# A change to a kernel

A Trainium2 kernel in Tile for eight cores. Each change is traced through the code before it is run; then its result is given, and at the end why.

## The inputs

From the reference program:

~~~python
D_MODEL = 1024
BATCH = 1
SEQ = 256
DEPTH = 2
HEAD_DIM = 64
MIX_WIDTH = D_MODEL
DIFF_WIDTH = MIX_WIDTH // 2
MOBA_WIDTH = MIX_WIDTH - DIFF_WIDTH
DIFF_HEADS = DIFF_WIDTH // (2 * HEAD_DIM)
DIFF_V_DIM = 2 * HEAD_DIM
MOBA_HEADS = MOBA_WIDTH // HEAD_DIM
PROJ_WIDTH = 3 * DIFF_WIDTH + 3 * MOBA_WIDTH
N_BIAS_HEADS = DIFF_HEADS + MOBA_HEADS
D_FF = ((8 * D_MODEL // 3 + 127) // 128) * 128
CONV_WIDTH = 3
DIFF_Q_BLOCK = 128
MOBA_BLOCK = 256
MOBA_TOPK = 3
MOBA_Q_CHUNK = 64
REL_BUCKETS = 32
REL_MAX_EXACT = REL_BUCKETS // 2
REL_MAX_DISTANCE = 1024
NORM_EPS = 1e-6
kernel_name = "hymba_diffattn_moba_convffn_trunk"
_drawn_inputs = setup_float32
def setup_float32(seed: int = 0) -> dict:
    key = jax.random.key(0)
    ks = jax.random.split(key, 14)
    f32 = jnp.float32
    nrm = lambda k, s: jax.random.normal(k, s, f32)
    resid = (2 * DEPTH) ** -0.5
    return {
        'x': nrm(ks[0], (BATCH, SEQ, D_MODEL)),
        'ln_attn_g': 1.0 + 0.02 * nrm(ks[1], (DEPTH, D_MODEL)),
        'w_in': nrm(ks[2], (DEPTH, D_MODEL, PROJ_WIDTH)) * D_MODEL ** -0.5,
        'qk_norm_g': 1.0 + 0.02 * nrm(ks[3], (DEPTH, 4, HEAD_DIM)),
        'diff_lambda': 0.1 * nrm(ks[4], (DEPTH, 4, HEAD_DIM)),
        'diff_subln_g': 1.0 + 0.02 * nrm(ks[5], (DEPTH, DIFF_V_DIM)),
        'w_out': nrm(ks[6], (DEPTH, MIX_WIDTH, D_MODEL)) * MIX_WIDTH ** -0.5 * resid,
        'ln_ffn_g': 1.0 + 0.02 * nrm(ks[7], (DEPTH, D_MODEL)),
        'w_up': nrm(ks[8], (DEPTH, D_MODEL, 2 * D_FF)) * D_MODEL ** -0.5,
        'conv_w': nrm(ks[9], (DEPTH, CONV_WIDTH, 2 * D_FF)) * CONV_WIDTH ** -0.5,
        'conv_b': 0.02 * nrm(ks[10], (DEPTH, 2 * D_FF)),
        'w_down': nrm(ks[11], (DEPTH, D_FF, D_MODEL)) * D_FF ** -0.5 * resid,
        'rel_bias': 0.5 * nrm(ks[12], (REL_BUCKETS, N_BIAS_HEADS)),
    }
def setup_float32(seed=0):
    import zlib
    import numpy as np
    out = dict(_drawn_inputs(seed))
    spreads = {}
    factors = {'ln_attn_g': 4.034,
     'qk_norm_g': 5.848,
     'diff_subln_g': 7.175,
     'ln_ffn_g': 4.862,
     'conv_b': 4.899}
    for name, (base, spread) in spreads.items():
        noise = np.random.default_rng([zlib.crc32(name.encode()), seed]).standard_normal(out[name].shape)
        drawn = base * np.exp(spread * noise) if base else spread * noise
        out[name] = __import__('jax').numpy.asarray(drawn.astype(out[name].dtype))
    for name, factor in factors.items():
        out[name] = (out[name] * factor).astype(out[name].dtype)
    return out
def setup_inputs():
    return {k: jnp.asarray(v).astype(jnp.bfloat16) for k, v in setup_float32(0).items()}
~~~

## The kernel

This version passes the check below.

~~~python
import math
import numpy as np
import ml_dtypes
import concourse.bass as bass
import concourse.tile as tile
from concourse import mybir
BF = mybir.dt.bfloat16
FP = mybir.dt.float16
F32 = mybir.dt.float32
AF = mybir.ActivationFunctionType
OP = mybir.AluOpType
AX = mybir.AxisListType
EPS = 1e-6
NEG = -1.0e30
MT = [(0, 128), (128, 128), (256, 96)]
def input_shard_spec():
    c8 = ("core_a", "core_b", "hbm")
    return {"w_out": (None, None, c8), "w_down": (None, c8, None)}
def _bucket(n):
    n = np.maximum(n, 0)
    nf = np.maximum(n, 16).astype(np.float32)
    large = 16 + (np.log(nf / np.float32(16)) / np.float32(math.log(1024 / 16)) * np.float32(16)).astype(np.int32)
    large = np.minimum(large, 31)
    return np.where(n < 16, n, large)
def _consts():
    c = np.zeros((128, 640), np.float32)
    c[:, 0:128] = np.eye(128)
    c[0:64, 128:192] = 1.0 / 64
    c[64:128, 192:256] = 1.0 / 64
    c[:, 256:384] = 1.0 / 1024
    c[:, 384:512] = 1.0 / 128
    c[:, 512:640] = np.fliplr(np.eye(128))
    e = np.zeros((33, 384), np.float32)
    for j in range(384):
        dist = 255 - j
        if dist >= 0:
            e[int(_bucket(np.array([dist]))[0]), j] = 1.0
        else:
            e[32, j] = NEG
    f = np.zeros((2, 128, 264), np.float32)
    f[0, :, 0:256] = 1.0
    f[1, :, 0:64] = 1.0
    f[1, :, 192:256] = 1.0
    f[0, :, 256], f[0, :, 257], f[0, :, 258] = 1.0, -0.5, 0.0
    f[1, :, 256], f[1, :, 257], f[1, :, 258] = 0.0, 0.0, 1.0
    return c.astype(ml_dtypes.bfloat16), e.astype(ml_dtypes.bfloat16), f.astype(ml_dtypes.bfloat16)
def kernel(tc, ins, outs):
    nc = tc.nc
    x_in, w_in, w_out, w_up, w_down = ins["x"], ins["w_in"], ins["w_out"], ins["w_up"], ins["w_down"]
    out = outs[0]
    V, A, T, G = nc.vector, nc.scalar, nc.tensor, nc.gpsimd
    np_c, np_e, np_f = _consts()
    c_dram = nc.inline_tensor(np_c, "consts_a")
    e_dram = nc.inline_tensor(np_e, "consts_e")
    f_dram = nc.inline_tensor(np_f, "consts_f")
    pid = nc.sync.partition_id()
    c4 = pid % 4
    g4 = pid // 4
    cbase = c4 * 128 + g4 * 1536
    apid = nc.scalar.partition_id()
    ac4, ag4 = apid % 4, apid // 4
    gpid = nc.gpsimd.partition_id()
    gg4 = gpid // 4
    scr = nc.dram_tensor("bias_scr", [2, 384], BF)
    LAM0 = [0.8 - 0.6 * math.exp(-0.3 * i) for i in range(2)]
    with tc.sbuf_pool(name="sb", bufs=1) as P, tc.psum_pool(name="ps", bufs=7) as PS, tc.psum_pool(name="pw", bufs=1) as PW, tc.sbuf_pool(name="wk", bufs=2) as W:
        A.preload_act_table_set("natural_log_exp_and_others")
        def ps(shape, dtype=F32):
            return PS.tile(shape, dtype, name="ps", tag="ps")
        def wt(shape, dtype, name):
            return W.tile(shape, dtype, name=name, tag=name)
        def bc(ap, axis, n):
            shp = list(ap.shape)
            if axis == 1:
                return ap.rearrange("p (o t) -> p o t", o=1).to_broadcast([shp[0], n, shp[1]])
            return ap.rearrange("p (t o) -> p t o", o=1).to_broadcast([shp[0], shp[1], n])
        D, DA, DG = nc.sync.dma_start, nc.scalar.dma_start, nc.gpsimd.dma_start
        xtok = P.tile([128, 2, 1024], BF, name="xtok")
        xsl = P.tile([128, 2, 128], BF, name="xsl")
        win = [P.tile([128, 3, 8, 128], BF, name=f"win{l}") for l in range(2)]
        wo = [P.tile([128, 8, 128], BF, name=f"wo{l}") for l in range(2)]
        wup = [P.tile([128, 8, 2, 352], BF, name=f"wup{l}") for l in range(2)]
        wdn = [P.tile([128, 3, 1024], BF, name=f"wdn{l}") for l in range(2)]
        cst = P.tile([128, 640], BF, name="cst")
        fcs = P.tile([128, 264], BF, name="fcs")
        rows = P.tile([8, 128], BF, name="rows")
        rowg = P.tile([16, 128], BF, name="rowg")
        rows2 = P.tile([6, 128], BF, name="rows2")
        lamr = P.tile([128, 2, 4, 64], BF, name="lamr")
        esel = P.tile([33, 384], BF, name="esel")
        relb = P.tile([32, 4], BF, name="relb")
        cw = P.tile([16, 352], BF, name="cw")
        cb = P.tile([128, 2, 2, 352], BF, name="cb")
        bsel = P.tile([33, 2], BF, name="bsel")
        bias = P.tile([128, 2, 256], BF, name="bias")
        ident, blk64, on1k, on128, flip = (cst[:, 128 * i:128 * i + 128] for i in range(5))
        def load_win(l, s):
            return D(out=win[l][:, s], in_=w_in[l, :, bass.ds(cbase + 512 * s, 128)].rearrange("(t p) c -> p t c", p=128))
        def load_wo(l):
            return D(out=wo[l][:], in_=w_out[l].rearrange("(t p) c -> p t c", p=128))
        def load_up(l, g, hf):
            return D(out=wup[l][:, 4 * hf:4 * hf + 4, g, :], in_=w_up[l, 512 * hf:512 * hf + 512, bass.ds(pid * 352 + 2816 * g, 352)].rearrange("(t p) c -> p t c", p=128))
        def load_dn(l, t):
            o, n = MT[t]
            return D(out=wdn[l][0:n, t, :], in_=w_down[l, o:o + n])
        V.memset(cw[:], 0.0)
        V.memset(bsel[32:33, :], 1.0)
        epsb = P.tile([128, 1], F32, name="epsb")
        V.memset(epsb[:], EPS)
        eps2 = P.tile([128, 1], F32, name="eps2")
        V.memset(eps2[:], EPS * EPS)
        epsf = P.tile([128, 128], F32, name="epsf")
        V.memset(epsf[:], EPS)
        eps8 = P.tile([128, 2, 128], BF, name="eps8")
        V.tensor_copy(eps8[:, 0, :], epsf[:])
        V.tensor_tensor(eps8[:, 1, :], epsf[:], eps8[:, 0, :], op=OP.subtract)
        one8 = P.tile([128, 128], BF, name="one8")
        V.memset(one8[:], 1.0)
        G.memset(cb[:], 0.0)
        ub = [P.tile([128, 2, 258], FP, name=f"ub{t}") for t in range(3)]
        for t in range(3):
            V.memset(ub[t][:, :, 0:2], 0.0)
        D(out=xtok[:, 0], in_=x_in[0, 0:128])
        D(out=cst[:], in_=c_dram[:, :])
        D(out=rowg[:], in_=ins["ln_attn_g"].rearrange("l (k p) -> (l k) p", p=128))
        DA(out=relb[:, 0:1], in_=ins["rel_bias"][:, bass.ds(ac4, 1)])
        DA(out=relb[:, 1:3], in_=ins["rel_bias"][:, bass.ds(ac4 * 2 + 4, 2)])
        DA(out=fcs[:], in_=f_dram[bass.ds(ag4, 1)].rearrange("o p f -> (o p) f"))
        DA(out=esel[:], in_=e_dram[:, :])
        D(out=xtok[:, 1], in_=x_in[0, 128:256])
        for s in (1, 0):
            load_win(0, s)
        for d in range(2):
            DG(out=rows[:, 64 * d:64 * d + 64], in_=ins["qk_norm_g"].rearrange("l i d -> (l i) d"))
        for g in range(2):
            DG(out=cw[8 * g:8 * g + 6, :], in_=ins["conv_w"][:, :, bass.ds(gpid * 352 + 2816 * g, 352)].rearrange("l j c -> (l j) c"))
        DG(out=lamr[:], in_=ins["diff_lambda"][:, :, :].partition_broadcast(128))
        DG(out=rows2[4:6, :], in_=ins["diff_subln_g"][:, :])
        DG(out=xsl[:], in_=x_in[0, :, bass.ds(gpid * 128, 128)].rearrange("(a p) c -> p a c", p=128))
        DG(out=rows2[0:2, :], in_=ins["ln_attn_g"][:, bass.ds(gpid * 128, 128)])
        DG(out=rows2[2:4, :], in_=ins["ln_ffn_g"][:, bass.ds(gpid * 128, 128)])
        for g in range(2):
            DG(out=cb[0:1, :, g, :], in_=ins["conv_b"][:, bass.ds(gpid * 352 + 2816 * g, 352)].rearrange("(o l) c -> o l c", o=1))
        yT = [[P.tile([128, 8, 128], FP, name=f"yT{l}{a}") for a in range(2)] for l in range(2)]
        x2T = [[P.tile([128, 8, 128], BF, name=f"x2T{l}{a}") for a in range(2)] for l in range(2)]
        st2 = [[P.tile([128, 128], BF, name=f"st2{l}{a}") for a in range(2)] for l in range(2)]
        rb = [[P.tile([128, 8, 128], BF, name=f"rb{l}{a}") for a in range(2)] for l in range(2)]
        x3T = [P.tile([128, 8, 128], BF, name=f"x3T{a}") for a in range(2)]
        st3 = [P.tile([128, 128], BF, name=f"st3{a}") for a in range(2)]
        oall = [P.tile([128, 1024], BF, name=f"oall{a}") for a in range(2)]
        for t in sum(st2, []) + st3:
            G.memset(t[:], 0.0)
        stats = sum(st2, []) + st3
        shared = sum(yT, []) + sum(x2T, []) + sum(st2, []) + sum(rb, []) + x3T + st3 + oall
        idf = P.tile([128, 128], FP, name="idf")
        gA = P.tile([128, 16], F32, name="gA")
        gT = P.tile([128, 48], F32, name="gT")
        flg = P.tile([128, 8], F32, name="flg")
        fd, nh, fm = flg[:, 0:1], flg[:, 1:2], flg[:, 2:3]
        gqk = P.tile([128, 2], F32, name="gqk")
        cf = P.tile([128, 2], F32, name="cf")
        subg = P.tile([128, 2], F32, name="subg")
        dg = P.tile([128, 2, 2, 3, 3, 128], BF, name="dg")
        cwT = P.tile([128, 3, 16], F32, name="cwT")
        vmask = fcs[:, 0:256].rearrange("p (m e) -> p m e", m=2)
        kn = [P.tile([128, 256], FP, name=f"kn{l}") for l in range(2)]
        vm = [P.tile([128, 2, 2, 128], FP, name=f"vm{l}") for l in range(2)]
        xg0 = [P.tile([128, 8, 128], FP, name=f"xg0{a}") for a in range(2)]
        gate_on = {}
        def hold(name, ins_):
            gate_on[name] = ins_.ins
        def after(dma, name):
            tc.add_manual_dep(dma.ins, gate_on[name].name, mybir.DependencyInfo(mybir.DependencyClass.Sync, mybir.DependencyReason.DATA), reason="load pacing")
        ET = mybir.EngineType
        with tc.collective(replica_groups=[list(range(8))], shared_outs=[t[0:8] if t in stats else t[:] for t in shared], sems=len(shared)) as cc:
            sems = list(cc.sems)
            def exchange(dst, src, pattern, rearr=False):
                s = sems.pop(0)
                if rearr:
                    n = cc.remote_dma_broadcast_einops(dst, src, remote_sem=s, rearrange=pattern)
                else:
                    n = cc.remote_dma_broadcast_einops(dst, src, remote_sem=s, repeat=pattern)
                cc.wait_inc(s, n, acquire=[dst])
            def warm(n):
                for _ in range(n):
                    pw = PW.tile([128, 512], F32, name="pw", tag="pw")
                    T.matmul(pw[:], lhsT=ident, rhs=cst[:, 0:512], start=True, stop=True)
            def setup_bias():
                V.tensor_copy(idf[:], ident)
                tr = ps([128, 16], BF)
                T.transpose(tr[:], rowg[:], ident[0:16, 0:16])
                V.tensor_copy(gA[:], tr[:])
                V.tensor_copy(flg[:], fcs[:, 256:264])
                bt = P.tile([32, 2], F32, name="bt")
                V.tensor_scalar(bt[:], relb[:, 1:3], flg[0:32, 2:3], None, op0=OP.mult)
                for i in range(2):
                    V.scalar_tensor_tensor(bsel[0:32, i:i + 1], relb[:, 0:1], flg[0:32, 0:1], bt[:, i:i + 1], op0=OP.mult, op1=OP.add)
                bv = ps([2, 384])
                T.matmul(bv[:], lhsT=bsel[:], rhs=esel[:], start=True, stop=True)
                bvs = P.tile([2, 384], BF, name="bvs")
                V.tensor_copy(bvs[:], bv[:])
                D(out=scr[:, :], in_=bvs[:])
                load_win(0, 2)
                s_ap = scr[:, :]
                D(out=bias[:], in_=bass.AP(s_ap.tensor, s_ap.offset, [[1, 128], [384, 2], [1, 256]]))
            def setup_qk():
                trb = ps([128, 8], BF)
                T.transpose(trb[:], rows[:], ident[0:8, 0:8])
                V.tensor_copy(gT[:, 0:8], trb[:])
                yield 0.2
                gg = P.tile([128, 4], F32, name="gg")
                for i in range(4):
                    V.scalar_tensor_tensor(gg[:, i:i + 1], gT[:, 2 * i:2 * i + 1], 0.125, gT[:, 2 * i + 1:2 * i + 2], op0=OP.mult, op1=OP.mult)
                for l in range(2):
                    V.tensor_scalar(gg[:, 2 * l + 1:2 * l + 2], gg[:, 2 * l + 1:2 * l + 2], fm, None, op0=OP.mult)
                    V.scalar_tensor_tensor(gqk[:, l:l + 1], gg[:, 2 * l:2 * l + 1], fd, gg[:, 2 * l + 1:2 * l + 2], op0=OP.mult, op1=OP.add)
            def setup_lam():
                lp = P.tile([128, 2, 2, 64], F32, name="lp")
                V.tensor_tensor(lp[:], lamr[:, :, 0::2, :], lamr[:, :, 1::2, :], op=OP.mult)
                yield 0.4
                ls = P.tile([128, 4], F32, name="ls")
                V.tensor_reduce(ls[:], lp[:].rearrange("p l i d -> p (l i) d"), axis=AX.X, op=OP.add)
                yield 0.4
                le = P.tile([128, 4], F32, name="le")
                A.activation(le[:], ls[:], AF.Exp)
                yield 0.3
                for l in range(2):
                    V.scalar_tensor_tensor(cf[:, l:l + 1], le[:, 2 * l + 1:2 * l + 2], -LAM0[l], le[:, 2 * l:2 * l + 1], op0=OP.add, op1=OP.subtract)
                    V.scalar_tensor_tensor(cf[:, l:l + 1], cf[:, l:l + 1], fd, fm, op0=OP.mult, op1=OP.add)
            def setup_out():
                trb = ps([128, 6], BF)
                T.transpose(trb[:], rows2[:], ident[0:6, 0:6])
                V.tensor_copy(gT[:, 32:38], trb[:])
                yield 0.2
                for l in range(2):
                    V.tensor_scalar(subg[:, l:l + 1], gT[:, 36 + l:37 + l], 1.0 - LAM0[l], None, op0=OP.mult)
                    V.scalar_tensor_tensor(subg[:, l:l + 1], subg[:, l:l + 1], fd, fm, op0=OP.mult, op1=OP.add)
            def setup_conv():
                for t, (o, n) in enumerate(MT):
                    tr2 = ps([128, 16], BF)
                    T.transpose(tr2[0:n, :], cw[:, o:o + n], ident[0:16, 0:16])
                    V.tensor_copy(cwT[0:n, t, :], tr2[0:n, :])
            def conv_diag(l, t):
                o, n = MT[t]
                for g in range(2):
                    for j in range(3):
                        c = 8 * g + 3 * l + j
                        V.tensor_scalar(dg[0:n, l, g, t, j, 0:n], ident[0:n, 0:n], cwT[0:n, t, c:c + 1], None, op0=OP.mult)
                    yield 0.4
            def norm_in(a):
                htok = wt([128, 1024], FP, f"htok{a}")
                ssq = wt([128, 1], F32, f"ssq{a}")
                A.activation(htok[:], xtok[:, a, :], AF.Square, accum_out=ssq[:])
                lnx = wt([128, 1], F32, f"lnx{a}")
                A.activation(lnx[:], ssq[:], AF.Ln, scale=1.0 / 1024, bias=epsb[:])
                rx = wt([128, 1], F32, f"rx{a}")
                A.activation(rx[:], lnx[:], AF.Exp, scale=-0.5)
                yield 1.8
                V.tensor_scalar(htok[:], xtok[:, a, :], rx[:], None, op0=OP.mult)
                yield 0.4
                for hf in range(2):
                    tp = ps([128, 4, 128], FP)
                    for k in range(4):
                        T.transpose(tp[:, k, :], htok[:, (4 * hf + k) * 128:(4 * hf + k + 1) * 128], idf[:])
                    V.tensor_tensor(xg0[a][:, 4 * hf:4 * hf + 4, :], tp[:], bc(gA[:, 4 * hf:4 * hf + 4], 2, 128), op=OP.mult)
                    yield 0.6
            def attn(l, a):
                nk = a + 1
                tok = slice(128 * a, 128 * a + 128)
                wi = win[l]
                xT = xg0[a] if l == 0 else x3T[a]
                pkq = ps([128, 2, 128])
                for i, s in enumerate((1, 0)):
                    for k in range(8):
                        mm = T.matmul(pkq[:, i, :], lhsT=wi[:, s, k, :], rhs=xT[:, k, :], start=k == 0, stop=k == 7)
                        if i == 0 and k == 0:
                            hold(f"attn{l}{a}", mm)
                yield 2.5 if l == 0 and a == 0 else 0.9
                ksq = wt([128, 2, 128], FP if l == 0 else BF, f"ksq{l}{a}")
                A.activation(ksq[:], pkq[:], AF.Square)
                pv = ps([128, 128])
                for k in range(8):
                    T.matmul(pv[:], lhsT=xT[:, k, :], rhs=wi[:, 2, k, :], start=k == 0, stop=k == 7)
                yield 0.5
                pn_ = ps([128, 2, 128])
                if l:
                    mt = ps([128, 1])
                    mm = T.matmul(mt[:], lhsT=st3[a][:], rhs=one8[:, 0:1], start=True, stop=True)
                    hold(f"stat3{a}", mm)
                    for i in range(2):
                        T.matmul(pn_[:], lhsT=eps8[:, i, :], rhs=bc(st3[a][:], 1, 2), start=i == 0, stop=False)
                T.matmul(pn_[:], lhsT=blk64, rhs=ksq[:], start=l == 0, stop=True)
                if l == 0:
                    V.tensor_tensor(vm[l][:, a], bc(pv[:], 1, 2), vmask, op=OP.mult)
                yield 0.3
                rkq = wt([128, 2, 128], F32, f"rkq{a}")
                A.activation(rkq[:], pn_[:], AF.Ln, bias=(eps2 if l else epsb)[:])
                if l:
                    rt = wt([128, 2], F32, f"rt{a}")
                    A.activation(rt[:, 0:1], mt[:], AF.Ln, bias=epsb[:])
                yield 0.6
                A.activation(rkq[:], rkq[:], AF.Exp, scale=-0.5)
                if l:
                    A.activation(rt[:, 1:2], rt[:, 0:1], AF.Exp, scale=-0.5)
                yield 0.55
                V.tensor_tensor(kn[l][:, tok], pkq[:, 0, :], rkq[:, 0, :], op=OP.mult)
                qn = wt([128, 128], FP, f"qn{a}")
                V.scalar_tensor_tensor(qn[:], pkq[:, 1, :], gqk[:, l:l + 1], rkq[:, 1, :], op0=OP.mult, op1=OP.mult)
                scs = []
                for m in range(2):
                    sc = ps([128, 128 * nk])
                    T.matmul(sc[:], lhsT=flip, rhs=bias[:, m, 128 * (1 - a):256], start=True, stop=False)
                    scs.append(sc)
                yield 0.6
                for m in range(2):
                    T.matmul(scs[m][:], lhsT=qn[64 * m:64 * m + 64, :], rhs=kn[l][64 * m:64 * m + 64, 0:128 * nk], start=False, stop=True)
                yield 0.25
                if l:
                    V.scalar_tensor_tensor(vm[l][:, a], bc(pv[:], 1, 2), rt[:, 1:2], vmask, op0=OP.mult, op1=OP.mult)
                pes, sms = [], []
                for m in range(2):
                    nmx = wt([128, 1], F32, f"nmx{m}{a}")
                    V.tensor_reduce(nmx[:], scs[m][:], axis=AX.X, op=OP.max, negate=True)
                    yield 0.3
                    pe = wt([128, 128 * nk], FP, f"pe{m}{a}")
                    sm = wt([128, 1], F32, f"sm{m}{a}")
                    A.activation(pe[:], scs[m][:], AF.Exp, bias=nmx[:], accum_out=sm[:])
                    pes.append(pe)
                    sms.append(sm)
                yield 0.35
                pts = []
                for m in range(2):
                    rec = wt([128, 1], F32, f"rec{m}{a}")
                    V.reciprocal(rec[:], sms[m][:])
                    pn = wt([128, 128 * nk], FP, f"pn{m}{a}")
                    if m == 0:
                        V.tensor_scalar(pn[:], pes[m][:], rec[:], None, op0=OP.mult)
                    else:
                        V.tensor_scalar(pn[:], pes[m][:], rec[:], cf[:, l:l + 1], op0=OP.mult, op1=OP.mult)
                    yield 0.25
                    tp = ps([128, nk, 128], FP)
                    for kt in range(nk):
                        T.transpose(tp[:, kt, :], pn[:, kt * 128:(kt + 1) * 128], idf[:])
                    pt = wt([128, nk, 128], FP, f"pt{m}{a}")
                    pts.append((pt, tp))
                for m in range(2):
                    yield 0.2
                    if m == 0:
                        V.tensor_copy(pts[m][0][:], pts[m][1][:])
                    else:
                        A.copy(pts[m][0][:], pts[m][1][:])
                yield 0.3
                py = ps([128, 128])
                for m in range(2):
                    for kt in range(nk):
                        T.matmul(py[:], lhsT=vm[l][:, kt, m, :], rhs=pts[m][0][:, kt, :], start=m + kt == 0, stop=m == 1 and kt == nk - 1)
                yield 0.3
                ysq = wt([128, 128], BF, f"ysq{a}")
                A.activation(ysq[:], py[:], AF.Square)
                yield 0.35
                pyn = ps([128, 128])
                T.matmul(pyn[:], lhsT=on128, rhs=ysq[:], start=True, stop=True)
                yield 0.2
                ry = wt([128, 128], F32, f"ry{a}")
                A.activation(ry[:], pyn[:], AF.Ln, bias=epsb[:])
                yield 0.35
                A.activation(ry[:], ry[:], AF.Exp, scale=nh)
                yield 0.4
                ys = wt([128, 128], FP, f"ys{a}")
                V.scalar_tensor_tensor(ys[:], py[:], subg[:, l:l + 1], ry[:], op0=OP.mult, op1=OP.mult)
                yield 0.3
                exchange(yT[l][a][:], ys[:], "R p f -> S p R f")
                yield 1.7
            resid = {}
            def send_x(px, gcol, xdst, sdst, key):
                xs = wt([128, 128], BF, f"xs{key[-1]}")
                V.tensor_scalar(xs[:], px[:], gT[:, gcol:gcol + 1], None, op0=OP.mult)
                sq = wt([128, 128], BF, f"sq{key[-1]}")
                A.activation(sq[:], px[:], AF.Square)
                yield 0.3
                exchange(xdst, xs[:], "R p f -> S p R f")
                pst = ps([1, 128])
                T.matmul(pst[:], lhsT=on1k[:, 0:1], rhs=sq[:], start=True, stop=True)
                yield 0.2
                srow = wt([1, 128], BF, f"srow{key[-1]}")
                V.tensor_copy(srow[:], pst[:])
                yield 0.25
                exchange(sdst, srow[:], "R p f -> S (R p) f")
                hi = P.tile([128, 128], BF, name=f"hi{key}")
                lo = P.tile([128, 128], BF, name=f"lo{key}")
                A.copy(hi[:], px[:])
                yield 0.4
                V.tensor_tensor(lo[:], px[:], hi[:], op=OP.subtract)
                resid[key] = (hi, lo)
            def proj(l, a):
                px = ps([128, 128])
                if l == 0:
                    T.matmul(px[:], lhsT=xsl[:, a, :], rhs=ident, start=True, stop=False)
                else:
                    for i in range(2):
                        T.matmul(px[:], lhsT=ident, rhs=resid[f"m{a}"][i][:], start=i == 0, stop=False)
                for h in range(8):
                    mm = T.matmul(px[:], lhsT=wo[l][:, h, :], rhs=yT[l][a][:, h, :], start=False, stop=h == 7)
                    if h == 0:
                        hold(f"proj{l}{a}", mm)
                yield 0.55
                yield from send_x(px, 34 + l, x2T[l][a][:], st2[l][a][0:8], f"p{l}{a}")
                yield 0.9
            def ffn(l, a):
                xT = x2T[l][a]
                act = wt([128, 3, 128], BF, f"act{a}")
                lo = 2 + 128 * a
                pus, pcs = [], []
                rr = wt([128, 128], F32, f"rr{a}")
                def silu(t):
                    n = MT[t][1]
                    pc = pcs[t]
                    ee = wt([128, 128], F32, f"ee{a}")
                    A.activation(ee[0:n], pc[0:n, 0, :], AF.Exp, scale=-1.0)
                    yield 0.35
                    e1 = wt([128, 128], F32, f"e1{a}")
                    V.tensor_scalar(e1[0:n], ee[0:n], 1.0e18, 1.0, op0=OP.min, op1=OP.add)
                    yield 0.2
                    A.activation(ee[0:n], e1[0:n], AF.Ln)
                    yield 0.35
                    A.activation(e1[0:n], ee[0:n], AF.Exp, scale=-1.0)
                    yield 0.35
                    ag = wt([128, 128], F32, f"ag{a}")
                    V.tensor_tensor(ag[0:n], pc[0:n, 0, :], e1[0:n], op=OP.mult)
                    V.tensor_tensor(act[0:n, t, :], pc[0:n, 1, :], ag[0:n], op=OP.mult)
                def conv(t):
                    o, n = MT[t]
                    V.tensor_tensor(ub[t][0:n, :, lo:lo + 128], pus[t][0:n], bc(rr[0:n], 1, 2), op=OP.mult)
                    yield 0.35
                    pc = ps([128, 2, 128])
                    pcs.append(pc)
                    for g in range(2):
                        T.matmul(pc[0:n, g, :], lhsT=cb[:, l, g, o:o + n], rhs=one8[:], start=True, stop=False)
                        for j in range(3):
                            T.matmul(pc[0:n, g, :], lhsT=dg[0:n, l, g, t, j, 0:n], rhs=ub[t][0:n, g, 128 * a + j:128 * a + j + 128], start=False, stop=j == 2)
                def up(t):
                    o, n = MT[t]
                    pu = ps([128, 2, 128])
                    pus.append(pu)
                    for g in range(2):
                        for k in range(8):
                            mm = T.matmul(pu[0:n, g, :], lhsT=wup[l][:, k, g, o:o + n], rhs=xT[:, k, :], start=k == 0, stop=k == 7)
                            if t == 0 and g == 0 and k == 0:
                                hold(f"ffn{l}{a}", mm)
                up(0)
                yield 0.4
                pst = ps([128, 128])
                mm = T.matmul(pst[:], lhsT=one8[:], rhs=st2[l][a][:], start=True, stop=True)
                hold(f"stat2{l}{a}", mm)
                yield 0.5
                A.activation(rr[:], pst[:], AF.Ln, bias=epsb[:])
                yield 0.4
                up(1)
                A.activation(rr[:], rr[:], AF.Exp, scale=-0.5)
                yield 0.35
                yield from conv(0)
                up(2)
                yield 0.5
                yield from conv(1)
                yield 0.1
                yield from silu(0)
                yield from conv(2)
                yield from silu(1)
                yield from silu(2)
                yield 0.35
                part = wt([128, 8, 128], BF, f"part{a}")
                for i in range(4):
                    pd = ps([128, 2, 128])
                    for m in range(2):
                        mm = 2 * i + m
                        for t, (o, n) in enumerate(MT):
                            T.matmul(pd[:, m, :], lhsT=wdn[l][0:n, t, mm * 128:(mm + 1) * 128], rhs=act[0:n, t, :], start=t == 0, stop=t == 2)
                    yield 0.35
                    if i % 2 == 0:
                        A.copy(part[:, 2 * i:2 * i + 2, :], pd[:])
                    else:
                        V.tensor_copy(part[:, 2 * i:2 * i + 2, :], pd[:])
                yield 0.4
                exchange(rb[l][a][:], part[:], "R p S f -> S p R f", rearr=True)
                yield 1.7
            def merge(l, a):
                hi, lo = resid[f"p{l}{a}"]
                pr = ps([128, 128])
                if l == 0:
                    T.matmul(pr[:], lhsT=ident, rhs=hi[:], start=True, stop=False)
                    T.matmul(pr[:], lhsT=ident, rhs=lo[:], start=False, stop=False)
                    for r in range(8):
                        mm = T.matmul(pr[:], lhsT=ident, rhs=rb[l][a][:, r, :], start=False, stop=r == 7)
                        if r == 0:
                            hold(f"merge{l}{a}", mm)
                    yield 0.55
                    yield from send_x(pr, 33, x3T[a][:], st3[a][0:8], f"m{a}")
                    yield 0.9
                else:
                    T.matmul(pr[:], lhsT=hi[:], rhs=ident, start=True, stop=False)
                    T.matmul(pr[:], lhsT=lo[:], rhs=ident, start=False, stop=False)
                    for r in range(8):
                        T.matmul(pr[:], lhsT=rb[l][a][:, r, :], rhs=ident, start=False, stop=r == 7)
                    yield 0.55
                    os_ = wt([128, 128], BF, f"os{a}")
                    V.tensor_copy(os_[:], pr[:])
                    yield 0.3
                    exchange(oall[a][:], os_[:], "R p f -> S p (R f)")
                    yield 1.7
                    D(out=out[0, 128 * a:128 * a + 128, :], in_=oall[a][:])
                    yield 0.1
            def head(a):
                yield from norm_in(a)
                yield from attn(0, a)
            def stream(a):
                yield from proj(0, a)
                yield from ffn(0, a)
                yield from merge(0, a)
                yield from attn(1, a)
                yield from proj(1, a)
                yield from ffn(1, a)
                yield from merge(1, a)
            def need(name):
                while name not in gate_on:
                    yield 0.3
            def setup():
                yield from setup_qk()
                yield 2.0
                yield from setup_lam()
                yield from setup_out()
                yield 0.5
                setup_conv()
                yield 0.5
                for t in range(3):
                    yield from conv_diag(0, t)
            def diag1():
                yield from need("stat200")
                for t in range(3):
                    yield from conv_diag(1, t)
            def loads():
                yield from need("stat201")
                for s in (1, 0, 2):
                    after(load_win(1, s), "stat201")
                after(load_wo(1), "stat201")
                yield from need("stat31")
                for hf in range(2):
                    for g in range(2):
                        after(load_up(1, g, hf), "stat31")
                yield from need("stat211")
                for t in range(3):
                    after(load_dn(1, t), "stat211")
            def run(*streams):
                clock = [[t0, i, s] for i, (t0, s) in enumerate(streams)]
                while clock:
                    c = min(clock)
                    try:
                        c[0] += next(c[2])
                    except StopIteration:
                        clock.remove(c)
            with tc.manual_schedule(engines={ET.PE, ET.Activation, ET.DVE, ET.Pool, ET.SP}):
                setup_bias()
                run((0.0, head(0)), (1.4, head(1)), (5.5, setup()))
                load_wo(0)
                for hf in range(2):
                    for g in range(2):
                        load_up(0, g, hf)
                for t in range(3):
                    load_dn(0, t)
            with tc.manual_schedule(engines={ET.Pool, ET.SP}):
                run((0.0, stream(0)), (1.2, stream(1)), (0.0, loads()), (0.0, diag1()))
~~~

## The check

Each version is built for the chip and then run in the instruction-level simulator with its race detector on. The run must end, and the outputs must be finite and agree with the reference within bounds. A version can fail by a data race, a semaphore race, a deadlock, NaN or inf, wrong values, a read of memory that it has not written, or a refusal by the build. The simulator fills memory that was never written with NaN and refuses most reads of bytes that still belong to an earlier tile. Tile gives a tile its slot at its first write; tiles of one tag take their slots in the order in which the code first writes them, while other ready work may be reordered; a deadlock over slots is found when the kernel is built.

## Change 1, to the kernel above

~~~diff
--- before.py
+++ after.py
@@ -90,7 +90,6 @@
         esel = P.tile([33, 384], BF, name="esel")
         relb = P.tile([32, 4], BF, name="relb")
         cw = P.tile([16, 352], BF, name="cw")
-        cb = P.tile([128, 2, 2, 352], BF, name="cb")
         bsel = P.tile([33, 2], BF, name="bsel")
         bias = P.tile([128, 2, 256], BF, name="bias")
         ident, blk64, on1k, on128, flip = (cst[:, 128 * i:128 * i + 128] for i in range(5))
@@ -116,7 +115,6 @@
         V.tensor_tensor(eps8[:, 1, :], epsf[:], eps8[:, 0, :], op=OP.subtract)
         one8 = P.tile([128, 128], BF, name="one8")
         V.memset(one8[:], 1.0)
-        G.memset(cb[:], 0.0)
         ub = [P.tile([128, 2, 258], FP, name=f"ub{t}") for t in range(3)]
         for t in range(3):
             V.memset(ub[t][:, :, 0:2], 0.0)
@@ -140,7 +138,7 @@
         DG(out=rows2[0:2, :], in_=ins["ln_attn_g"][:, bass.ds(gpid * 128, 128)])
         DG(out=rows2[2:4, :], in_=ins["ln_ffn_g"][:, bass.ds(gpid * 128, 128)])
         for g in range(2):
-            DG(out=cb[0:1, :, g, :], in_=ins["conv_b"][:, bass.ds(gpid * 352 + 2816 * g, 352)].rearrange("(o l) c -> o l c", o=1))
+            DG(out=cw[8 * g + 6:8 * g + 8, :], in_=ins["conv_b"][:, bass.ds(gpid * 352 + 2816 * g, 352)])
         yT = [[P.tile([128, 8, 128], FP, name=f"yT{l}{a}") for a in range(2)] for l in range(2)]
         x2T = [[P.tile([128, 8, 128], BF, name=f"x2T{l}{a}") for a in range(2)] for l in range(2)]
         st2 = [[P.tile([128, 128], BF, name=f"st2{l}{a}") for a in range(2)] for l in range(2)]
@@ -149,7 +147,7 @@
         st3 = [P.tile([128, 128], BF, name=f"st3{a}") for a in range(2)]
         oall = [P.tile([128, 1024], BF, name=f"oall{a}") for a in range(2)]
         for t in sum(st2, []) + st3:
-            G.memset(t[:], 0.0)
+            V.memset(t[:], 0.0)
         stats = sum(st2, []) + st3
         shared = sum(yT, []) + sum(x2T, []) + sum(st2, []) + sum(rb, []) + x3T + st3 + oall
         idf = P.tile([128, 128], FP, name="idf")
@@ -162,6 +160,7 @@
         subg = P.tile([128, 2], F32, name="subg")
         dg = P.tile([128, 2, 2, 3, 3, 128], BF, name="dg")
         cwT = P.tile([128, 3, 16], F32, name="cwT")
+        ncb = P.tile([128, 3, 2], F32, name="ncb")
         vmask = fcs[:, 0:256].rearrange("p (m e) -> p m e", m=2)
         kn = [P.tile([128, 256], FP, name=f"kn{l}") for l in range(2)]
         vm = [P.tile([128, 2, 2, 128], FP, name=f"vm{l}") for l in range(2)]
@@ -195,6 +194,7 @@
                 V.tensor_scalar(bt[:], relb[:, 1:3], flg[0:32, 2:3], None, op0=OP.mult)
                 for i in range(2):
                     V.scalar_tensor_tensor(bsel[0:32, i:i + 1], relb[:, 0:1], flg[0:32, 0:1], bt[:, i:i + 1], op0=OP.mult, op1=OP.add)
+            def setup_bias2():
                 bv = ps([2, 384])
                 T.matmul(bv[:], lhsT=bsel[:], rhs=esel[:], start=True, stop=True)
                 bvs = P.tile([2, 384], BF, name="bvs")
@@ -240,12 +240,13 @@
                     tr2 = ps([128, 16], BF)
                     T.transpose(tr2[0:n, :], cw[:, o:o + n], ident[0:16, 0:16])
                     V.tensor_copy(cwT[0:n, t, :], tr2[0:n, :])
+                    G.tensor_scalar(ncb[0:n, t, :], cwT[0:n, t, 6:8], -1.0, None, op0=OP.mult)
             def conv_diag(l, t):
                 o, n = MT[t]
                 for g in range(2):
                     for j in range(3):
                         c = 8 * g + 3 * l + j
-                        V.tensor_scalar(dg[0:n, l, g, t, j, 0:n], ident[0:n, 0:n], cwT[0:n, t, c:c + 1], None, op0=OP.mult)
+                        G.tensor_scalar(dg[0:n, l, g, t, j, 0:n], ident[0:n, 0:n], cwT[0:n, t, c:c + 1], None, op0=OP.mult)
                     yield 0.4
             def norm_in(a):
                 htok = wt([128, 1024], FP, f"htok{a}")
@@ -275,7 +276,7 @@
                         mm = T.matmul(pkq[:, i, :], lhsT=wi[:, s, k, :], rhs=xT[:, k, :], start=k == 0, stop=k == 7)
                         if i == 0 and k == 0:
                             hold(f"attn{l}{a}", mm)
-                yield 2.5 if l == 0 and a == 0 else 0.9
+                yield 0.9
                 ksq = wt([128, 2, 128], FP if l == 0 else BF, f"ksq{l}{a}")
                 A.activation(ksq[:], pkq[:], AF.Square)
                 pv = ps([128, 128])
@@ -416,7 +417,7 @@
                     n = MT[t][1]
                     pc = pcs[t]
                     ee = wt([128, 128], F32, f"ee{a}")
-                    A.activation(ee[0:n], pc[0:n, 0, :], AF.Exp, scale=-1.0)
+                    A.activation(ee[0:n], pc[0:n, 0, :], AF.Exp, scale=-1.0, bias=ncb[0:n, t, l:l + 1])
                     yield 0.35
                     e1 = wt([128, 128], F32, f"e1{a}")
                     V.tensor_scalar(e1[0:n], ee[0:n], 1.0e18, 1.0, op0=OP.min, op1=OP.add)
@@ -426,8 +427,8 @@
                     A.activation(e1[0:n], ee[0:n], AF.Exp, scale=-1.0)
                     yield 0.35
                     ag = wt([128, 128], F32, f"ag{a}")
-                    V.tensor_tensor(ag[0:n], pc[0:n, 0, :], e1[0:n], op=OP.mult)
-                    V.tensor_tensor(act[0:n, t, :], pc[0:n, 1, :], ag[0:n], op=OP.mult)
+                    V.scalar_tensor_tensor(ag[0:n], pc[0:n, 0, :], cwT[0:n, t, 6 + l:7 + l], e1[0:n], op0=OP.add, op1=OP.mult)
+                    V.scalar_tensor_tensor(act[0:n, t, :], pc[0:n, 1, :], cwT[0:n, t, 14 + l:15 + l], ag[0:n], op0=OP.add, op1=OP.mult)
                 def conv(t):
                     o, n = MT[t]
                     V.tensor_tensor(ub[t][0:n, :, lo:lo + 128], pus[t][0:n], bc(rr[0:n], 1, 2), op=OP.mult)
@@ -435,9 +436,8 @@
                     pc = ps([128, 2, 128])
                     pcs.append(pc)
                     for g in range(2):
-                        T.matmul(pc[0:n, g, :], lhsT=cb[:, l, g, o:o + n], rhs=one8[:], start=True, stop=False)
                         for j in range(3):
-                            T.matmul(pc[0:n, g, :], lhsT=dg[0:n, l, g, t, j, 0:n], rhs=ub[t][0:n, g, 128 * a + j:128 * a + j + 128], start=False, stop=j == 2)
+                            T.matmul(pc[0:n, g, :], lhsT=dg[0:n, l, g, t, j, 0:n], rhs=ub[t][0:n, g, 128 * a + j:128 * a + j + 128], start=j == 0, stop=j == 2)
                 def up(t):
                     o, n = MT[t]
                     pu = ps([128, 2, 128])
@@ -524,15 +524,17 @@
                 while name not in gate_on:
                     yield 0.3
             def setup():
+                setup_bias2()
+                yield 2.0
                 yield from setup_qk()
-                yield 2.0
-                yield from setup_lam()
-                yield from setup_out()
-                yield 0.5
+                yield 1.0
                 setup_conv()
-                yield 0.5
                 for t in range(3):
                     yield from conv_diag(0, t)
+                yield 0.2
+                yield from setup_lam()
+                yield 1.5
+                yield from setup_out()
             def diag1():
                 yield from need("stat200")
                 for t in range(3):
@@ -559,7 +561,7 @@
                         clock.remove(c)
             with tc.manual_schedule(engines={ET.PE, ET.Activation, ET.DVE, ET.Pool, ET.SP}):
                 setup_bias()
-                run((0.0, head(0)), (1.4, head(1)), (5.5, setup()))
+                run((0.0, head(0)), (2.6, head(1)), (2.0, setup()))
                 load_wo(0)
                 for hf in range(2):
                     for g in range(2):
~~~

### Trace

1. Hunks in order.
- `cb` tile and its Pool memset are removed.
- Conv bias DMAs now land in `cw[8g+6:8g+8]`, shape [2, 352] per g.
- The `st2`/`st3` memsets move from Pool to DVE.
- New tile `ncb` [128, 3, 2] F32.
- `setup_bias` is split; the `bv` matmul, `scr` store, `load_win(0, 2)` and `bias` load become `setup_bias2`.
- `setup_conv` gains a Pool `tensor_scalar` into `ncb`; `conv_diag` moves from DVE to Pool.
- The `attn` yield of 2.5 for l=0, a=0 becomes 0.9.
- `silu` adds the bias through `ncb` and `cwT`; the conv bias matmuls go, and `start` becomes `j == 0`.
- `setup` is reordered; start times become 0.0, 2.6 and 2.0.

2. Conv bias layout. `conv_w` fills rows 8g..8g+5 as 8g+3l+j, and the bias fills rows 6,7 (g=0) and 14,15 (g=1). `V.memset(cw[:], 0.0)` precedes both in program order and Tile orders the overlap. After the transpose, `cwT[:, t, 6 + l]` is the gate bias and `cwT[:, t, 14 + l]` the up bias, which are the columns `silu` names. `dg` uses c = 8g+3l+j, at most 13 and never 6 or 7, so no column collides.

3. The `silu` arithmetic. Formerly pc held conv + b. Now Exp computes exp(-pc - b) through `scale=-1.0, bias=ncb[0:n, t, l:l + 1]`. Then (pc0 + b0)·sigmoid is formed, and multiplied by (pc1 + b1). This is the same function. For t=2, n=96 bounds both the writes and the reads of `ncb` and `cwT`.

4. PSUM flags. Each g runs j=0,1,2, with `start` at j=0. The g=0 and g=1 groups share a bank, but g=0 has finished accumulating before g=1's start clears the bits, and clearing leaves the data alone, as the Trainium skill's page "PSUM — Partial Sum Buffer" states. Nothing accumulates into g=0 afterwards. No loss there.

5. Pool operands. `ncb`, `cwT`, `ident` and `dg` are all SBUF pool `P` tiles, so no Pool instruction touches PSUM. `cwT` is written by DVE and read by Pool; Tile emits that semaphore. SBUF use falls: `cb` was 2·2·352·2 = 2816 bytes, while `ncb` is 24 bytes.

6. Memsets of `st2`/`st3` on DVE. They remain ahead of the collective block in the code, and the `stat` matmuls read the tiles after those writes in traced order. The collective's entry synchronization is not printed; the memsets are local writes to the same tiles as before.

7. Which write comes before which read in `run`? The scheduler takes the stream with the lowest clock, and that order is the program order in which Tile records dependences. Stream head(0) starts at 0.0; setup at 2.0. A read emitted before its only write gets no dependence on that write. The clocks must be worked by hand.

8. Clock of head(0). `norm_in` yields 1.8, 0.4, 0.6, 0.6, so attn(0,0) begins at 3.4 with `pkq`.
- 0.9 → 4.3: `ksq`, `pv`.
- 0.5 → 4.8: `pn_`, `vm`.
- 0.3 → 5.1: Ln; 0.6 → 5.7: Exp.
- 0.55 → 6.25: `kn`, `qn` (reads `gqk`), bias matmuls.
- 0.6 → 6.85: score matmuls; 0.25 → 7.1: `nmx0`.
- 0.3 → 7.4: `pe0`, `nmx1`; 0.3 → 7.7: `pe1`.
- 0.35 → 8.05: `rec0`, `pn0`; 0.25 → 8.3: `tp0`, then for m=1 `rec1` and `pn1`.
At 8.3 the line `V.tensor_scalar(pn[:], pes[m][:], rec[:], cf[:, l:l + 1], op0=OP.mult, op1=OP.mult)` is emitted, reading `cf[:, 0:1]`.

9. Clock of setup.
- 2.0: `setup_bias2`; yield 2.0 → 4.0.
- 4.0: rows transpose; 0.2 → 4.2: `gg`, `gqk`; yield 1.0 → 5.2.
- 5.2: `setup_conv` and the first `conv_diag` group; six yields of 0.4 → 7.6.
- 7.6: yield 0.2 → 7.8: `lp`; 0.4 → 8.2: `ls`; 0.4 → 8.6: `le`; 0.3 → 8.9: `cf`.

10. The reads against those writes. `bias` and `win0[:, 2]` are written at 2.0 and read at 6.25 and 4.3: closed by the clocks. `gqk` is written at 4.2 and read at 6.25: closed. `subg` comes at 8.9 + 1.5 + 0.2 = 10.6; head(0) reaches `ys` through 8.55, 8.75, 8.95, 9.25, 9.55, 9.9, 10.1, 10.45 and 10.85, so its read follows by 0.25.

11. Is `cf` covered by an earlier writer? It is allocated by `cf = P.tile([128, 2], F32, name="cf")`; no memset or DMA names it. Its only writers are the two `V.scalar_tensor_tensor(cf[:, l:l + 1], ...)` lines in `setup_lam`, emitted at 8.9. The read at 8.3 is therefore emitted 0.6 earlier. Both are DVE instructions in the manually scheduled block, whose engines include `ET.DVE`, so the read executes first.

12. Cross-check with the version before the change. There head(0) paused 2.5, putting the `cf` read at 9.9, and setup ran 5.5, 5.7, 7.7, 8.1, 8.5, 8.8, putting the `cf` write at 8.8. The order held by 1.1. The shorter yield and `setup_lam` moving behind six diagonal steps reverse it. Head(1) starts at 2.6 and reads `cf` at 10.9, so only tile row 0 of layer 0 is affected.

13. Weighing. The bias rearrangement, the Pool work and the PSUM groups come out sound. The `cf` read before any write does not depend on timing: the yields fix it at trace time on every core. The tile holds unwritten bytes at that read, or has no slot at all, since a slot arrives with the first write. The forecast is a read of never-written memory, ahead of the NaN that it would spread into `pn`; a refusal at build over the unwritten tile is the lesser alternative.

Verdict before the run: it reads memory that it has not written, or goes out of bounds (chance of passing: 4 in 100).

### Result

The version read memory that it had not written, or went out of bounds.

~~~text
concourse.bass_interp.WorkerFailure: Worker process crashed during simulation: 1 (exit code 1), 2 (exit code 1), 3 (exit code 1), 4 (exit code 1), 5 (exit code 1), 6 (exit code 1), 7 (exit code 1), 8 (exit code 1)
Worker 1 raised RuntimeError: Attempt to read data for sbuf tensor cf_207 (id: 62) accessed memory that's uninitialized
(The other workers' errors are in this exception's `raised`, and on stderr.)
~~~

## Trying a fix

Step 11 found it: the message's `cf` tensor is read by `pn` at clock 8.3, while `setup_lam` writes it at 8.9. The repair can trace `setup_lam` earlier; placing it before `setup_conv` keeps the shortened yield, the Pool work and the clock of `setup_out`.

~~~diff
--- before.py
+++ after.py
@@ -529,9 +529,9 @@
                 yield from setup_qk()
                 yield 1.0
+                yield from setup_lam()
                 setup_conv()
                 for t in range(3):
                     yield from conv_diag(0, t)
                 yield 0.2
-                yield from setup_lam()
                 yield 1.5
                 yield from setup_out()
~~~

`setup_lam` now starts at 5.2 and writes `cf` at 6.3, two units before the read at 8.3. `subg` stays at 10.6, still ahead of 10.85. `setup_conv` moves to 6.3, where the two `sc` tiles and head(1)'s `pkq` are live; one short `tr2` at a time fits seven slots. The conv bias arithmetic, Pool diagonals and DVE memsets ran unproven behind the first fault, but they look sound, so a pass is likely. Chance of passing: 88 in 100.

The patched version passed the check.

The pass confirms that moving `setup_lam` is enough and exposes no second fault; the patched version was not run on a chip. It cures the fault: `cf` is now emitted at 6.3, ahead of its read. It gives up 1.1 on the clock for `setup_conv` and the first diagonals. A separate stream for `setup_lam` that starts before 7.2 should also serve, since it writes `cf` 1.1 after its start; that was not run. `subg` keeps its margin of 0.25. The Pool and bias hunks were not tested alone.

## Why change 1 failed

Code order decides what a read depends on, and `run` makes that order by always advancing the stream with the smallest clock. Before the change, `yield 2.5` protected the read: 9.9 against a write at 8.8.

A chip would be harmed (not run). The Trainium skill's TensorE page gives DVE a strict FIFO queue, so the earlier read takes stale bytes and scales `pn` wrongly.

The trace in hindsight. The forecast was right, and for the right cause. Steps 8, 9 and 11 decided it, and they hold.

Step 13 left open a tile that has "no slot at all" and a refusal at build. The result settles that: the build went through, and the simulator caught the read. Step 6 left out the collective's entry synchronization; the patched version has the same `st2` and `st3` memsets and passes, which settles that doubt for the checker only. No second fault was named.

To carry over. When a change alters a yield, a start time or the place of a setup generator among streams merged by a clock, add up the start time and the yields to each read of a setup tile and to the write that it needs, and compare the two. Here `cf` missed by 0.6.
